# A change to a kernel

A Trainium2 kernel in Tile. Each change is traced through the code before it is run; then its result is given, and at the end why.

## The inputs

From the reference program:

~~~python
D_MODEL = 1024
BATCH = 1
SEQ = 512
DEPTH = 1
ATT_PATTERNS = ((128, 1), (512, 4), (2048, 16))
ATT_GROUPS = len(ATT_PATTERNS)
ATT_HEADS = 8
ATT_HEAD_DIM = 64
ATT_WIDTH = ATT_HEADS * ATT_HEAD_DIM
ATT_BLOCK = 128
RWKV_WIDTH = D_MODEL
RWKV_HEAD_DIM = 64
RWKV_HEADS = RWKV_WIDTH // RWKV_HEAD_DIM
DECAY_LORA = 64
AAA_LORA = 64
GATE_LORA = 160
D_FF = 2816
CONV_WIDTH = 3
N_BRANCHES = 2
ATT_IN = ATT_GROUPS * 3 * ATT_WIDTH
RWKV_IN = 3 * RWKV_WIDTH + DECAY_LORA + AAA_LORA + GATE_LORA
GATE_IN = N_BRANCHES * D_MODEL
N_IN = ATT_IN + RWKV_IN + GATE_IN
RMS_EPS = 1e-6
GN_EPS = 64e-5
kernel_name = 'hybrid_dilated_attn_rwkv7_convffn_adaln'
_drawn_inputs = setup_inputs
def setup_inputs(seed: int = 0) -> dict:
    key = jax.random.key(seed)
    ks = iter(jax.random.split(key, 32))
    f32 = jnp.float32
    L, D, C = DEPTH, D_MODEL, RWKV_WIDTH
    def nrm(shape, scale):
        return jax.random.normal(next(ks), shape, f32) * scale
    ramp = (jnp.arange(C, dtype=f32) / (C - 1)) ** 0.85
    inputs = {}
    inputs['x'] = nrm((BATCH, SEQ, D), 1.0)
    inputs['c'] = nrm((BATCH, D), 1.0)
    inputs['w_ada'] = nrm((L, D, 6 * D), 0.3 * D ** -0.5)
    inputs['b_ada'] = nrm((L, 6 * D), 0.02)
    inputs['norm1_w'] = 1.0 + nrm((L, D), 0.05)
    inputs['w_in'] = nrm((L, D, N_IN), D ** -0.5)
    inputs['b_gate'] = nrm((L, GATE_IN), 0.1)
    inputs['mu_shift'] = jax.random.uniform(next(ks), (L, RWKV_IN), f32)
    inputs['w0'] = -6.5 + 5.0 * ramp + nrm((L, C), 0.1)
    inputs['w2'] = nrm((L, DECAY_LORA, C), 0.1 * DECAY_LORA ** -0.5)
    inputs['a0'] = nrm((L, C), 0.1)
    inputs['a2'] = nrm((L, AAA_LORA, C), AAA_LORA ** -0.5)
    inputs['g2'] = nrm((L, GATE_LORA, C), GATE_LORA ** -0.5)
    inputs['k_k'] = 0.85 + nrm((L, C), 0.05)
    inputs['k_a'] = 1.0 + nrm((L, C), 0.05)
    inputs['r_k'] = nrm((L, RWKV_HEADS, RWKV_HEAD_DIM), 0.1)
    inputs['lnx_w'] = 1.0 + nrm((L, C), 0.05)
    inputs['lnx_b'] = nrm((L, C), 0.02)
    inputs['w_att_out'] = nrm((L, ATT_WIDTH, D), ATT_WIDTH ** -0.5)
    inputs['w_rwkv_out'] = nrm((L, C, D), C ** -0.5)
    inputs['w_o'] = nrm((L, D, D), D ** -0.5)
    inputs['norm2_w'] = 1.0 + nrm((L, D), 0.05)
    inputs['w_up'] = nrm((L, D, 2 * D_FF), D ** -0.5)
    inputs['conv_w'] = nrm((L, CONV_WIDTH, 2 * D_FF), CONV_WIDTH ** -0.5)
    inputs['conv_b'] = nrm((L, 2 * D_FF), 0.02)
    inputs['w_down'] = nrm((L, D_FF, D), D_FF ** -0.5)
    inputs['norm_f_w'] = 1.0 + nrm((D,), 0.05)
    return inputs
def setup_inputs(seed=0):
    import zlib
    import numpy as np
    out = dict(_drawn_inputs(seed))
    spreads = {}
    factors = {'b_ada': 3.007,
     'norm1_w': 5.862,
     'b_gate': 8.0,
     'w2': 64.0,
     'a0': 8.0,
     'k_k': 200.0,
     'k_a': 7.638,
     'lnx_w': 200.0,
     'lnx_b': 200.0,
     'norm2_w': 29.544,
     'conv_b': 64.0,
     'w0': 6.216}
    for name, (base, spread) in spreads.items():
        noise = np.random.default_rng([zlib.crc32(name.encode()), seed]).standard_normal(out[name].shape)
        drawn = base * np.exp(spread * noise) if base else spread * noise
        out[name] = __import__('jax').numpy.asarray(drawn.astype(out[name].dtype))
    for name, factor in factors.items():
        out[name] = (out[name] * factor).astype(out[name].dtype)
    return out
~~~

## The kernel

This version passes the check below. Parts that the changes do not touch are left out, as marked.

~~~python
import heapq
import math
from contextlib import ExitStack
import concourse.bass as bass
import concourse.tile as tile
from concourse import mybir
from concourse._compat import with_exitstack
from concourse.masks import make_identity
F32 = mybir.dt.float32
F32R = mybir.dt.float32r
AF = mybir.ActivationFunctionType
ALU = mybir.AluOpType
AX = mybir.AxisListType
PSUM = bass.MemoryType.PSUM
DRAM = bass.MemoryType.DRAM
P = 128
S = 512
D = 1024
KD = D // P
NT = S // P
FF = 2816
NFF = FF // P
# ... lines 23 to 35 left out
        self.eng, self.us, self.fn, self.prio, self.take, self.give = eng, us, fn, prio, take, give
        self.lag, self.name, self.marks = lag, name, marks
        self.left, self.at, self.users, self.uid = 0, 0.0, [], 0
class Plan:
# ... lines 40 to 50 left out
    def join(self, deps, give=(), marks=()):
        return self.add("NO", 0.0, lambda: None, deps, give=give, marks=marks)
    def run(self):
# ... lines 54 to 60 left out
        done = 0
        while events:
            now = events[0][0]
            while events and events[0][0] <= now + 1e-9:
                _, kind, _, t = heapq.heappop(events)
# ... lines 66 to 97 left out
C_, E_, W_, V_, I_, M_, S_, U_ = 0.0, 1.0, 2.0, 200.0, 200.15, 220.0, 1.0, 10.0
class Late:
    pool = None
    def tile(self, *a, **kw):
        return self.pool.tile(*a, **kw)
class Layer:
# ... lines 104 to 110 left out
    def n(self, s):
        self.uid += 1
        return f"{s}_{self.uid}"
# ... lines 114 to 116 left out
    def mm(self, out, lhsT, rhs, start, stop):
        return self.nc.tensor.matmul(out, lhsT, rhs, start=start, stop=stop)
    def tr(self, out, in_, start=True, stop=True):
        self.nc.tensor.matmul(
            out, in_, self.ident[: in_.shape[0], : in_.shape[0]],
            is_transpose=True, start=start, stop=stop,
        )
    def gemm(self, out, lh, rh, kt, first=True, last=True):
        for k in range(kt):
# ... lines 126 to 129 left out
            self.mm(out, al, bh, False, last and k == kt - 1)
# ... lines 131 to 143 left out
    def halves_w(self, kt, n, pool=None, tag="w", **kw):
        size = max(1024, kt * n)
        hl = []
        for x in ("hi", "lo"):
            t = (pool or self.wp).tile([P, size], F32R, tag=tag + x, name=self.n(tag + x), **kw)
            hl.append(t[:, : kt * n].rearrange("p (k f) -> p k f", k=kt))
        return hl
    def split_w(self, raw, lo_eng=None, pool=None, tag="w", **kw):
        kt, n = raw.shape[1], raw.shape[2]
        hl = self.halves_w(kt, n, pool, tag, **kw)
        self.nc.scalar.copy(hl[0], raw)
        (lo_eng or self.nc.vector).tensor_tensor(hl[1], raw, hl[0], op=ALU.subtract)
        return hl
# ... lines 157 to 195 left out
    def vec_cols(self, b, items, pool, psum, take, deps=(), marks=()):
        nc, pl = self.nc, self.pl
        d, r, loads = {}, 0, []
        for name, v, nrow in items:
# ... lines 200 to 207 left out
        def load():
# ... lines 209 to 215 left out
        def turn():
            d["ps"] = psum()
            self.tr(d["ps"][:, :r], d["rows"][:r])
        prio = W_ + self.bodies
        t = pl.add("DMA", 0.4 * len(loads), load, deps, prio, lag=2.0, name="vec")
        t = pl.add("PE", 0.25, turn, [t], S_, take=(take,), name="vec")
        return pl.add("DVE", 0.25, lambda: nc.vector.tensor_copy(self.cols[:, b, :r], d["ps"][:, :r]), [t], E_,
                      give=(take,), name="vec", marks=marks)
    def vec_rest(self, pool, psum, take, deps):
        nc, cp, pl = self.nc, self.cp, self.pl
        add = lambda b, items: self.vec_cols(b, items, pool, psum, take, deps, ("att",))
# ... lines 227 to 233 left out
        def scaled(name, m, a):
            s = self.col[name]
            o = cp.tile([P, s.shape[1]], F32, name=self.n(name))
            todo.append((o, s, m, a))
            return o
        self.omu = scaled("mu", -1.0, 1.0)
        self.omu2 = scaled("mu2", -1.0, 1.0)
        self.w0h = scaled("w0", 0.5, 0.0)
        self.a0h = scaled("a0", 0.5, 0.0)
        self.kkn = scaled("k_k", -1.0, 0.0)
        self.kkh = scaled("k_k", 0.5, 0.0)
        self.kah = scaled("k_a", 0.5, 0.0)
        self.kao = scaled("k_a", -0.5, 1.0)
        self.bgh = scaled("b_gate", 0.5, 0.0)
        def scale():
            for o, s, m, a in todo:
                nc.gpsimd.tensor_scalar(o, s, m, a, op0=ALU.mult, op1=ALU.add)
        self.vec1 = pl.add("POOL", 1.5, scale, [t], M_, name="vec", marks=("att",))
# ... lines 252 to 261 left out
    def ada_rest(self):
        nc, pl = self.nc, self.pl
        self.ada2 = {}
        end = []
        for part, name in ((2, "gt1"), (3, "sh2"), (4, "sc2"), (5, "gt2")):
            d, prev = {}, None
            for k in range(KD):
                def load(k=k, d=d, part=part):
                    d["raw", k] = self.accp.tile([P, D], F32, tag="araw", name=self.n("araw"), bufs=2)
                    nc.sync.dma_start(d["raw", k], self.w_ada[0][k * P : (k + 1) * P, part * D : (part + 1) * D])
# ... lines 272 to 278 left out
                prio = W_ + self.bodies + 10
                t = pl.add("DMA", 1.6, load, [self.wide], prio, take=("araw2",), lag=2.2, name="ada")
                prev = pl.add("DVE", 1.3 if k else 0.75, step, [t, prev], prio, take=() if k else ("acc2",),
                              give=("araw2",), lag=3.0 if k == KD - 1 else 0.0, name="ada")
                yield
            if name in ("sh2", "sc2"):
                self.ada2[name] = self.cp.tile([P, KD], F32, name=name)
                def cols(d=d):
                    d["ps"] = self.aps.tile([P, 256], F32, tag="po", name=self.n("ada"), bufs=2)
                    for j in range(KD):
                        self.mm(d["ps"][:, j : j + 1], d["acc"][:, j * P : (j + 1) * P], self.ones[:, :1], j == 0, j == KD - 1)
                def biased(d=d, part=part, name=name):
                    nc.vector.tensor_tensor(self.ada2[name], d["ps"][:, :KD],
                                            self.col["b_ada"][:, part * KD : part * KD + KD], op=ALU.add)
                t = pl.add("PE", 1.8, cols, [prev], S_, take=("po",), give=("acc2",), name="ada")
                end.append(pl.add("DVE", 0.2, biased, [t], E_, give=("po",), marks=("att",), name="ada"))
            else:
                self.ada2[name] = self.dr.tile([1, D], F32, name=name + "_d")
                def row(d=d, part=part):
                    d["row"] = self.accp.tile([1, D], F32, tag="row", name=self.n("row"), bufs=1)
                    nc.sync.dma_start(d["row"], self.b_ada[:, part * D : (part + 1) * D])
                t0 = pl.add("DMA", 0.3, row, [prev], W_ + self.bodies, take=("row",), lag=2.0, name="ada")
                for q in range(4):
                    def rows(q=q, d=d):
                        d["ps", q] = self.aps.tile([P, 256], F32, tag="po", name=self.n("ada"), bufs=2)
                        self.mm(d["ps", q][:1, :], self.ones[:, :1], d["acc"][:, q * 256 : q * 256 + 256], True, True)
                    def biased(q=q, d=d):
                        sl = d["row"][:, q * 256 : q * 256 + 256]
                        nc.vector.tensor_tensor(sl, d["ps", q][:1, :], sl, op=ALU.add)
                    t1 = pl.add("PE", 0.5, rows, [prev], S_, take=("po",), give=("acc2",) if q == 3 else (), name="ada")
                    t0 = pl.add("DVE", 0.4, biased, [t0, t1], E_, give=("po",), name="ada")
                end.append(pl.add("DMA", 0.3, lambda d=d, name=name: nc.sync.dma_start(self.ada2[name], d["row"]), [t0],
                                  W_ + self.bodies, give=("row",), lag=2.0, marks=("att",), name="ada"))
        self.g2c = self.cp.tile([P, KD], F32, name="g2c")
        self.ada_end = pl.add("DVE", 0.15, lambda: nc.vector.scalar_tensor_tensor(
            self.g2c, self.ada2["sc2"], 1.0, self.col["norm2_w"], op0=ALU.add, op1=ALU.mult), end + [self.vec1], M_,
            marks=("att",), name="ada")
    def norm_T(self, xn, n, hi, lo, g, b, pool, psp):
        nc = self.nc
        for kq in range(0, KD, 4):
            ps = psp("tr")
            for k in range(kq, kq + 4):
                self.tr(ps[:, (k - kq) * P : (k - kq + 1) * P], xn[:, k * P : (k + 1) * P])
            for k in range(kq, kq + 4):
                t = pool.tile([P, P], F32, tag="hf", name=self.n("hf"))
                nc.vector.tensor_scalar(
                    t, ps[:, (k - kq) * P : (k - kq + 1) * P], g[:, k : k + 1], b[:, k : k + 1],
                    op0=ALU.mult, op1=ALU.add,
                )
                sl = slice(n * P, (n + 1) * P)
                nc.scalar.copy(hi[:, k, sl], t)
                nc.gpsimd.tensor_tensor(lo[:, k, sl], t, hi[:, k, sl], op=ALU.subtract)
    def begin(self):
# ... lines 332 to 334 left out
        two = "raw w mm sp acc ht wvraw attT sc sm pr pts pt po araw2 acc2 px k gg y ld psb".split()
        self.pl = Plan(**{x: 1 for x in one}, **{x: 2 for x in two}, uv=2, araw=10, ekraw=4)
# ... lines 337 to 339 left out
        self.lw = rp.tile([P, S], F32R, name="lw")
        self.la = rp.tile([P, S], F32R, name="la")
        self.sg0h = rp.tile([P, S], F32R, name="sg0h")
        self.sg0l = rp.tile([P, S], F32R, name="sg0l")
        self.sg1 = rp.tile([96, S], F32R, name="sg1")
    def start(self):
        nc, tc, pl, cp = self.nc, self.tc, self.pl, self.cp
        self.hhi = self.hp.tile([P, KD, S], F32R, name="hhi")
        self.hlo = self.hp.tile([P, KD, S], F32R, name="hlo")
        es = self.att_ctx = ExitStack()
        self.ek = es.enter_context(tc.tile_pool(name="ek", bufs=1, reuse_waits="tile"))
        self.ap = es.enter_context(tc.tile_pool(name="ap", bufs=1, reuse_waits="tile"))
        self.wk = es.enter_context(tc.tile_pool(name="awk", bufs=2, reuse_waits="tile"))
        self.aps, self.accp, self.awl = [Late() for _ in range(3)]
        first, self.acc_ctx = ExitStack(), ExitStack()
        sx = first.enter_context(tc.tile_pool(name="sx", bufs=1, side="right", reuse_waits="tile"))
        sp = first.enter_context(tc.tile_pool(name="stps", bufs=1, space=PSUM, reuse_waits="tile"))
        psp = lambda s, tag="sp", bufs=2: sp.tile([P, 512], F32, tag=tag, name=self.n(s), bufs=bufs)
        D_ = lambda us, fn, deps=(), prio=W_, **kw: pl.add("DMA", us, fn, deps, prio, marks=("start",), **kw)
        pe = lambda us, fn, deps, prio=S_, **kw: pl.add("PE", us, fn, deps, prio, marks=("start",), **kw)
        dve = lambda us, fn, deps, prio=E_, **kw: pl.add("DVE", us, fn, deps, prio, marks=("start",), **kw)
        sca = lambda us, fn, deps, prio=E_, **kw: pl.add("ACT", us, fn, deps, prio, marks=("start",), **kw)
        pool = lambda us, fn, deps, prio=E_, **kw: pl.add("POOL", us, fn, deps, prio, marks=("start",), **kw)
        vec = self.vec_cols(0, [("c", self.c[0], 8), ("b_ada", self.b_ada[0], 48), ("norm1_w", self.norm1_w[0], 8)],
                            sx, lambda: psp("vec"), "sp", (), ("start",))
        wm = {}
        def warm():
            if not wm:
                wm["ps"] = psp("warm", "early3", 1)
            self.mm(wm["ps"][:, :P], self.ident, self.ident, True, True)
        t = None
        for i in range(56):
            t = pe(2.05 if i == 0 else 0.45 if i < 8 else 0.23, warm, [t], 50.0, name="warm")
        xt, ready = {}, []
        for i in range(NT):
            s = {}
            def load(i=i):
                xt[i] = sx.tile([P, D], F32, name=f"xt{i}")
                nc.sync.dma_start(xt[i], self.x[0][i * P : (i + 1) * P, :])
            def square(i=i, s=s):
                s["ss"] = sx.tile([P, 1], F32, tag="ss", name=self.n("ss"), bufs=4)
                jk = self.hlo[:, 2 * i : 2 * i + 2, :].rearrange("p k s -> p (k s)")
                nc.scalar.activation(jk, xt[i], AF.Square, accum_out=s["ss"])
            def var(s=s):
                s["v"] = sx.tile([P, 1], F32, tag="vv", name=self.n("vv"), bufs=4)
                nc.vector.tensor_scalar(s["v"], s["ss"], 1.0 / D, RMS_EPS, op0=ALU.mult, op1=ALU.add)
            def root(s=s):
# ... lines 387 to 401 stand in the diff
        self.hk = []
        pms = {}
        vd = {}
# ... lines 405 to 412 stand in the diff
            for k in range(KD):
                def load(k=k, a=a, c0=c0, n=n):
                    a[k] = sx.tile([P, 512], F32, tag="araw", name=self.n("araw"), bufs=10)[:, : 2 * n]
                    nc.sync.dma_start(a[k].rearrange("p (x f) -> p x f", x=2),
                                      self.w_ada[0][k * P : (k + 1) * P, : 2 * D].rearrange("p (x f) -> p x f", x=2)
                                      [:, :, c0 * P : c0 * P + n])
                def step(k=k, a=a, n=n):
                    ck = self.col["c"][:, k : k + 1]
                    if k == 0:
                        a["acc"] = sx.tile([P, 512], F32, tag="acc", name=self.n("acc"), bufs=2)[:, : 2 * n]
                        nc.vector.tensor_scalar(a["acc"], a[k], ck, 0.0, op0=ALU.mult, op1=ALU.add)
                    else:
                        nc.vector.scalar_tensor_tensor(a["acc"], a[k], ck, a["acc"], op0=ALU.mult, op1=ALU.add)
                def direct(k=k, a=a, first=not straight, n=n):
                    if first:
                        a["ps"] = psp("ada")
                    for j in range(2 * n // P):
                        self.mm(a["ps"][:, j : j + 1], a[k][:, j * P : (j + 1) * P], self.col["c"][:, k : k + 1],
                                first and j == 0, False)
                t = D_(0.36 * (c1 - c0), load, prio=W_ + c, take=("araw",), lag=2.0, name="ada")
                if k in STRAIGHT[c]:
                    straight.append(pe((0.1, 0.5, 0.85)[c1 - c0], direct, [t, vec, *straight[-1:]], 0.4, take=() if straight else ("sp",),
                                       give=("araw",), name="ada"))
                else:
                    prev = dve((0.68 if k else 0.5) if c1 - c0 == 2 else 0.4, step, [t, prev, vec], 1.5, take=() if k else ("acc",), give=("araw",), name="ada")
            def cols(a=a, n=n, first=not straight):
                if first:
                    a["ps"] = psp("ada")
                m = 2 * n // P
                for j in range(m):
                    self.mm(a["ps"][:, j : j + 1], a["acc"][:, j * P : (j + 1) * P], self.ones[:, :1], first and j == 0, j == m - 1)
            def biased(a=a, c0=c0, c1=c1):
                sl, ba, m = slice(c0, c1), self.col["b_ada"], c1 - c0
                nc.vector.tensor_tensor(self.sh1[:, sl], a["ps"][:, :m], ba[:, sl], op=ALU.add)
                nc.vector.tensor_tensor(self.g1c[:, sl], a["ps"][:, m : 2 * m], ba[:, KD + c0 : KD + c1], op=ALU.add)
                nc.vector.scalar_tensor_tensor(self.g1c[:, sl], self.g1c[:, sl], 1.0, self.col["norm1_w"][:, sl],
# ... lines 449 to 470 stand in the diff
                w["raw"] = self.ek.tile([P, 2, 512], F32, tag="raw", name=self.n("raw"), bufs=4)
                for j in range(2):
                    nc.sync.dma_start(
                        w["raw"][:, j, :].rearrange("p (a f) -> p a f", a=2),
                        self.w_in[0][(2 * c + j) * P : (2 * c + j + 1) * P, :1024].rearrange("p (a f) -> p a f", a=2)
                        [:, :, :256])
            def rows_hi(w=w):
                w["w"] = [self.wp.tile([P, 2, 512], F32R, tag="w" + x, name=self.n("w" + x)) for x in ("hi", "lo")]
                nc.scalar.copy(w["w"][0], w["raw"])
            def rows_lo(w=w):
                nc.vector.tensor_tensor(w["w"][1], w["raw"], w["w"][0], op=ALU.subtract)
            def v_load(c=c, w=w):
                w["v"] = self.ek.tile([P, 2, 256], F32, tag="wvraw", name=self.n("wvraw"), bufs=2)
                nc.sync.dma_start(w["v"], self.w_in[0][2 * c * P : (2 * c + 2) * P, 1024:1280].rearrange(
                    "(k p) f -> p k f", p=P))
            def v_hi(c=c, w=w):
                if c == 0:
                    v_tiles()
                nc.scalar.copy(vd["w"][0][:, 2 * c : 2 * c + 2], w["v"])
            def v_lo(c=c, w=w):
                nc.vector.tensor_tensor(vd["w"][1][:, 2 * c : 2 * c + 2], w["v"], vd["w"][0][:, 2 * c : 2 * c + 2],
                                        op=ALU.subtract)
            t = D_(1.5, rows, prio=W_ + c + 0.5, take=("ekraw",), lag=2.0, name="rows")
            t = sca(1.07, rows_hi, [t], 2.0, take=("w",), name="rows hi")
            wt = dve(1.25, rows_lo, [t], 2.0, give=("ekraw",), name="rows lo")
            t = D_(0.75, v_load, prio=W_ + c + 0.5, take=("wvraw",), lag=2.0, name="v rows")
# ... lines 497 to 517 stand in the diff
            def out(e=e):
                dst = self.early[e // 2][:, e % 2, :]
                if e < 2:
                    nc.scalar.activation(dst, pms[e], AF.Copy, scale=-0.125)
                else:
                    nc.vector.tensor_copy(dst, pms[e])
            self.early_t.append((sca if e < 2 else dve)(0.65, out, [prods[e - 4]], take=(f"qk{e // 2}1",) if e % 2 == 0 else (),
                                                        name="early"))
        self.v_first = vd
        def close():
            first.close()
            self.aps.pool = es.enter_context(tc.tile_pool(name="aps", bufs=2, space=PSUM, reuse_waits="tile"))
            self.awl.pool = es.enter_context(tc.tile_pool(name="awl", bufs=1, reuse_waits="tile"))
            self.accp.pool = self.acc_ctx.enter_context(tc.tile_pool(name="accp", bufs=1, side="right", reuse_waits="tile"))
        self.wide = pl.add("NO", 0, close, [t for t in pl.tasks if "start" in t.marks], name="wide")
    def masks(self):
        nc = self.nc
        self.m0 = m0 = self.ap.tile([P, 256], F32, name="m0")
        self.m12 = m12 = self.ap.tile([P, 256], F32, name="m12")
        nc.gpsimd.memset(m0, 0.0)
        nc.gpsimd.memset(m12, 0.0)
        sel = nc.gpsimd.affine_select
        sel(out=m0[:, :P], in_=m0[:, :P], compare_op=ALU.is_ge, fill=BIG, base=0,
            pattern=[[1, P]], channel_multiplier=-1)
        for m in (m0[:, P:], m12[:, :P], m12[:, P:]):
            sel(out=m, in_=m, compare_op=ALU.is_ge, fill=BIG, base=0,
                pattern=[[-1, P]], channel_multiplier=1)
    def share_rows(self):
# ... lines 546 to 551 left out
        for r, c in ((slice(0, 32), 0), (slice(32, 64), 32), (slice(64, P), 0)):
            nc.gpsimd.tensor_copy(h[r], one(r, c))
        for x in self.share:
            for r, c in ((slice(0, 64), 64), (slice(64, P), 0)):
# ... lines 556 to 563 left out
    def hT(self, k):
        return self.hhi[:, k, :], self.hlo[:, k, :]
    def v_unit(self, d, b, k, prio, deps, marks=()):
        nc, pl = self.nc, self.pl
        def prod():
            if k == 0:
                d["pm", b] = self.mmp("v")
            hi, lo = d["w"]
            hh, hl = self.hT(k)
            for q in range(2):
                tok = slice((b + q) * P, (b + q + 1) * P)
                for x, (a, w) in enumerate(((hh, hi), (hl, hi), (hh, lo))):
                    self.mm(d["pm", b][:, q * 256 : q * 256 + 256], a[:, tok], w[:, k, :],
                            q == 0 and k == 0 and x == 0, q == 1 and k == KD - 1 and x == 2)
        t = d["unit", b] = pl.add("PE", 0.74, prod, [*deps, d.get(("unit", b))], U_ + prio, take=("mm",) if k == 0 else (),
                                  name="v", marks=marks)
        return t
# ... lines 581 to 588 left out
    def attention(self):
        nc, tc, pl = self.nc, self.tc, self.pl
# ... lines 591 to 598 left out
        sca = lambda us, fn, deps, prio=E_, **kw: pl.add("ACT", us, fn, deps, prio, **kw)
# ... lines 600 to 602 left out
        def proj_T(g, part, hf):
            tag = f"qk{part}{g}"
            d, ts = {}, []
            for i in range(2):
                tick()
                t, b = self.body(tag, self.w_in[0][:, g * 1536 + part * 512 + hf * 256 + i * P :][:, :P], KD, "mm",
                                 lambda: self.mmp("qk"), self.hT)
                def out(i=i, b=b):
# ... lines 611 to 615 left out
                    if part == 0:
                        nc.scalar.activation(dst, src, AF.Copy, scale=-0.125)
# ... lines 618 to 620 left out
                t = (dve if part else sca)(us, out, [t] + ts[-1:] + ([self.wide] if g != 1 else []),
                                           take=(tag,) if i == 0 else (), give=("mm",), name=tag)
                ts.append(t)
            return lambda: d["t"], pl.join(ts)
        def proj_V(hf):
# ... lines 626 to 628 left out
            for q in range(2):
                def load(q=q):
# ... lines 631 to 633 left out
                def hi(q=q):
                    if q == 0:
                        d["w"] = [self.ek.tile([P, 2048], F32R, tag="wv" + x, name=self.n("wv"), bufs=1).rearrange(
                            "p (k f) -> p k f", k=KD) for x in ("hi", "lo")]
                    nc.scalar.copy(d["w"][0][:, 4 * q : 4 * q + 4], d["raw", q])
                def lo(q=q):
                    k4 = slice(4 * q, 4 * q + 4)
                    nc.vector.tensor_tensor(d["w"][1][:, k4], d["raw", q], d["w"][0][:, k4], op=ALU.subtract)
                t = pl.add("DMA", 1.6, load, (), W_ + o_, take=("wvraw",), lag=2.2, name="v")
                t = sca(1.06, hi, [t, prev], W_ + o_, take=("wv",) if q == 0 else (), name="v hi")
                d["lo", q] = prev = dve(1.25, lo, [t], W_ + o_, give=("wvraw",), name="v lo")
            return d
        def proj_V12(hf):
            d, los = {}, []
            o_ = self.bodies = self.bodies + 1
            for c in range(4):
                def load(c=c):
# ... lines 651 to 656 left out
                def hi(c=c):
                    if c == 0:
                        lo4 = [self.ek.tile([P, 2048], F32R, tag="wv" + x, name=self.n("wvlo"), bufs=1).rearrange(
                            "p (k f) -> p k f", f=512) for x in ("hi", "lo")]
                        d["lo"] = [lo4[c // 2][:, 2 * (c % 2) : 2 * (c % 2) + 2] for c in range(4)]
                    d["hi", c] = self.ek.tile([P, 2, 512], F32R, tag="raw", name=self.n("wvhi"), bufs=4)
                    nc.scalar.copy(d["hi", c], d["raw", c])
                def lo(c=c):
                    nc.vector.tensor_tensor(d["lo"][c], d["raw", c], d["hi", c], op=ALU.subtract)
                t = pl.add("DMA", 1.6, load, (), W_ + o_, take=("wvraw",), lag=2.2, name="v12")
                t = sca(1.06, hi, [t] + los[-1:], W_ + o_, take=("ekraw", "wv") if c == 0 else ("ekraw",), name="v12 hi")
                los.append(dve(1.25, lo, [t], W_ + o_, give=("wvraw",), name="v12 lo"))
            outs, prev = [], None
            for b in range(4):
                tick()
                o_ = self.bodies = self.bodies + 1
                tok = slice(b, S, 4)
                t = None
                for k in range(KD):
                    for j in range(3):
                        def unit(b=b, k=k, j=j, tok=tok):
                            if k + j == 0:
                                d["pm", b] = self.mmp("v")
                            wh, wl = d["hi", k // 2][:, k % 2, :], d["lo"][k // 2][:, k % 2, :]
                            hh, hl = self.hT(k)
                            x, w = ((hh, wh), (hl, wh), (hh, wl))[j]
                            self.mm(d["pm", b], x[:, tok], w, k + j == 0, k == KD - 1 and j == 2)
                        t = pe(0.237, unit, [t, los[k // 2] if j == 0 else None], U_ + o_,
# ... lines 685 to 690 left out
            pl.join([t], give=("wv", "ekraw", "ekraw", "ekraw", "ekraw"))
            return lambda: d["v"], pl.join(outs)
        def attend(gi, hf, order, blocks, width, mask, V, ready, prio):
            last, pos, scs, got = {0: [], 1: []}, {}, [], []
            S0, E0 = S_ + prio, E_ + prio
            for n, i, new, end in order:
                d = {"sc": {}, "pr": {}}
# ... lines 698 to 713 left out
                def exp(h, n=n, d=d, wd=wd, hd=hd):
                    d["pr"][h] = wk.tile([P, 256], F32, tag="pr", name=self.n("pr"))
                    nc.scalar.activation(d["pr"][h][:, :wd], d["sm", h][:, :wd], AF.Exp,
                                         bias=stt[gi][:, n, 0, hd(h) : hd(h) + 1], scale=-1.0,
                                         accum_out=stt[gi][:, n, 1, hd(h) : hd(h) + 1])
                def turn(d=d, wd=wd):
                    d["pt"] = self.aps.tile([P, 2, 256], F32, tag="pt", name=self.n("pt"), bufs=2)
                    for h in range(2):
                        for j in range(0, wd, P):
                            self.tr(d["pt"][:, h, j : j + P], d["pr"][h][:, j : j + P],
                                    h == 0 and j == 0, h == 1 and j == wd - P)
# ... lines 725 to 727 left out
                def values(n=n, i=i, d=d, new=new, end=end):
                    if new:
                        pos[n] = self.aps.tile([P, 256], F32, tag="po", name=self.n("po"), bufs=2)
                    vs = V(n)
                    for j, v in enumerate(vs):
                        for h in range(2):
                            c0 = i * P + h * 64
                            self.mm(pos[n][h * 64 : h * 64 + 64, i * P : i * P + P], v[:, c0 : c0 + 64],
                                    d["pts"][:, h, j * P : (j + 1) * P], new and j == 0, end and j == len(vs) - 1)
# ... lines 737 to 742 left out
                sc = pe(0.5 if gi == 0 else 0.85, scores, [ready(i), self.wide], S0, take=("sc", "sc"), name="sc",
                        marks=() if gi else ("long",))
                scs.append(sc)
                prs = []
                for h in range(2):
                    t = dve(0.51 if wd == 256 else 0.37, lambda h=h, stat=stat: stat(h), [sc], E0, take=("sm",), give=("sc",),
                            name="stat")
                    prs.append(sca(0.7 if wd == 256 else 0.58, lambda h=h, exp=exp: exp(h), [t], E0, take=("pr",), give=("sm",),
                                   name="exp"))
                stats[gi].extend(prs)
                t = pe(0.46 * wd / 256, turn, prs, S0, take=("pt",), give=("pr", "pr"), name="pt")
# ... lines 754 to 767 left out
        def pack(q, k, i, room, deps, take):
            d, ts = {}, []
            def hi(h):
                if h == 0:
                    d["t"] = room()
                qp, kh, _ = d["t"]
                r, x = slice(64 * h, 64 * h + 64), slice(64 - 64 * h, 128 - 64 * h)
                nc.scalar.copy(qp[h][r], q()[r, i])
                nc.scalar.copy(kh[h][r], k()[r, i])
                nc.scalar.copy(kh[h][x], k()[r, i])
            def lo(h):
                qp, kh, kl = d["t"]
                r, x = slice(64 * h, 64 * h + 64), slice(64 - 64 * h, 128 - 64 * h)
                nc.vector.tensor_tensor(qp[h][x], q()[r, i], qp[h][r], op=ALU.subtract)
                nc.vector.tensor_tensor(kl[h][r], k()[r, i], kh[h][r], op=ALU.subtract)
                nc.vector.tensor_tensor(kl[h][x], k()[r, i], kh[h][r], op=ALU.subtract)
# ... lines 784 to 806 left out
        for hf in range(2):
# ... lines 808 to 826 left out
            def blk0(i, h, n, hf=hf):
                lo = max(0, n - 1) * P
                qp, kh, kl = packs[hf, i][0]()
                return [(qp[h][:, n * P : (n + 1) * P], x[h][:, lo : lo + 256], 0) for x in (kh, kl)]
            vd = vds[hf]
            vt = [vd["out", 0], vd["out", 2]]
            last, _ = attend(0, hf, order0, blk0, lambda n: 256 if n else 128, lambda: self.m0,
                             lambda n, vd=vd: [vd["v"][:, b, :] for b in range(max(0, n - 1), n + 1)],
# ... lines 835 to 845 left out
        for hf in range(2):
            (q1, a), (k1, b) = proj_T(1, 0, hf), proj_T(1, 1, hf)
            (q2, c), (k2, e) = proj_T(2, 0, hf), proj_T(2, 1, hf)
            v12, vt = proj_V12(hf)
            def blk12(i, h, n, q1=q1, k1=k1, q2=q2, k2=k2):
                sl, rows = slice(n * P, (n + 1) * P), slice(64 * h, 64 * h + 64)
                return [(q1()[rows, i, sl], k1()[rows, i, sl], 0), (q2()[rows, i, sl], k2()[rows, i, sl], P)]
            ready = pl.join([a, b, c, e, vt, m2])
            last, sc = attend(1, hf, order12, blk12, lambda n: 256, lambda: self.m12,
# ... lines 855 to 857 left out
        for _ in ada:
            pass
        heads = pl.add("POOL", 3.0, self.share_rows, sc, E_, take=("qk02", "qk12"), name="heads")
        def pre():
            self.acc_ctx.close()
            pp = self.pp.pool = self.pre_ctx.enter_context(
                tc.tile_pool(name="pp", bufs=1, side="right", reuse_waits="tile"))
# ... lines 865 to 902 left out
        for gi in range(2):
            d = {}
            def turn(gi=gi, d=d):
                d["ps"] = self.aps.tile([P, S], F32, tag="pt", name=self.n("pe"), bufs=2)
                for n in range(4):
                    self.tr(d["ps"][:8, n * P : (n + 1) * P], shares[gi][1][:, n, :], n == 0, n == 3)
            def hi(gi=gi, d=d):
                nc.scalar.copy(self.share[gi][:8], d["ps"][:8])
            def lo(gi=gi, d=d):
                nc.vector.tensor_tensor(self.share[gi][32:40], d["ps"][:8], self.share[gi][:8], op=ALU.subtract)
# ... lines 913 to 915 left out
        for i in range(4):
            d = {}
            def turn(gi, i=i, d=d):
                d["w", gi] = self.aps.tile([P, S], F32, tag="pt", name=self.n("pw"), bufs=2)
                self.mm(d["w", gi], self.heads[:, i * P : (i + 1) * P], self.share[gi], True, True)
            def scale(gi, i=i, d=d):
# ... lines 922 to 932 left out
    def rwkv(self, tail):
        nc, tc, pl = self.nc, self.tc, self.pl
# ... lines 935 to 937 left out
        def open_():
            self.att_ctx.close()
            pool = lambda st, room, name, bufs=1, **kw: setattr(
                room, "pool", st.enter_context(tc.tile_pool(name=name, bufs=bufs, reuse_waits="tile", **kw)))
# ... lines 942 to 986 left out
        nc, pl = self.nc, self.pl
# ... lines 988 to 1007 left out
    def weights(self, name, d, src, kt, make, prio, deps=(), take=(), buf=()):
        nc, pl = self.nc, self.pl
        n = src.shape[1]
        us = kt * n / 1000
        def load():
            d["raw"] = self.load_w(src, kt, n)
        def hi():
            d["w"] = make()
            nc.scalar.copy(d["w"][0], d["raw"])
        def lo():
            nc.vector.tensor_tensor(d["w"][1], d["raw"], d["w"][0], op=ALU.subtract)
# ... lines 1019 to 1021 left out
    def shift(self, t, pm, mu, omu, out, take=(), give=(), rows=P, name="shift", deps=()):
        nc, pl = self.nc, self.pl
# ... lines 1024 to 1033 left out
    def lora(self):
        nc, pl, pp = self.nc, self.pl, self.pp
        col = self.lora_w
        sub = lambda *a: nc.vector.tensor_tensor(*a, op=ALU.subtract)
        def gate(c0, n, mu, omu, tb):
# ... lines 1039 to 1047 left out
            def hi():
                if n == P:
                    nc.scalar.copy(self.sg0h, d["t"])
                else:
                    nc.scalar.copy(self.sg1[:32, :], d["t"])
                    nc.scalar.copy(self.sg1[64:96, :], d["t"])
            def lo():
                sub(*((self.sg0l, d["t"], self.sg0h) if n == P else (self.sg1[32:64, :], d["t"], self.sg1[:32, :])))
# ... lines 1056 to 1074 left out
        nc, pl = self.nc, self.pl
# ... lines 1076 to 1084 left out
    def pair(self, g, i):
        nc, pl = self.nc, self.pl
# ... lines 1087 to 1097 left out
        sca = lambda us, fn, deps, prio=V, **kw: pl.add("ACT", us, fn, deps, prio, **kw)
# ... lines 1099 to 1102 left out
        def halves(t, x):
# ... lines 1104 to 1141 left out
        fb = sca(0.75, lambda: act(put("fb", lambda: t512("kkn")), d["fk"], AF.Identity, scale=ch(self.kkh),
                                   bias=ch(self.kkh)), [ta], take=("fb",))
# ... lines 1144 to 1160 left out
        at = [gr["room"]] if g else []
# ... lines 1162 to 1179 left out
        pl.join([kr, br], give=("ein",))
        pl.join([ar, br], give=("k",))
        def norm():
# ... lines 1183 to 1195 left out
        def turn(q):
            pt = d["pt", q] = self.psx("pt")
            for cc in range(4):
                self.tr(pt[:, cc * P : (cc + 1) * P], d["bk"][:, 4 * q + cc, :], cc == 0, cc == 3)
# ... lines 1200 to 1207 left out
        pl.join([rr, gpt], give=("cs",))
# ... lines 1209 to 1215 left out
        pl.join([rr, rk], give=("k",))
# ... lines 1217 to 1243 left out
        d["vd"] = shifted(u, lambda b=b: b["pm"], 2, deps=[gr["room"]], out=lambda: put("v", lambda: gp.tile([P, S], F32, tag="v",
# ... lines 1245 to 1258 left out
    def inverse(self, g):
        nc, pl, pp, gr = self.nc, self.pl, self.ip, self.grp[g]
        prs = self.prs[g]
        d = {}
        I = I_ + (0.1, 0.2, 0.5, 0.6)[g]
        dve = lambda us, fn, deps, prio=I, **kw: pl.add("DVE", us, fn, deps, prio, **kw)
        sca = lambda us, fn, deps, prio=I, **kw: pl.add("ACT", us, fn, deps, prio, **kw)
# ... lines 1266 to 1286 left out
        def scaled():
            lt = d["lt"]
            nc.vector.tensor_tensor(lt, lt, d["rn"].unsqueeze(2).to_broadcast([P, 32, 32]), op=ALU.mult)
# ... lines 1290 to 1355 left out
        copy = (nc.vector.tensor_copy, nc.scalar.copy)
# ... lines 1357 to 1364 left out
    def inverse16(self, g):
        nc, pl, pp, gr = self.nc, self.pl, self.ip, self.grp[g]
        prs = self.prs[g]
        d = {}
        I = I_ + (0.1, 0.2, 0.5, 0.6)[g]
        dve = lambda us, fn, deps, prio=I, **kw: pl.add("DVE", us, fn, deps, prio, **kw)
        sca = lambda us, fn, deps, prio=I, **kw: pl.add("ACT", us, fn, deps, prio, **kw)
# ... lines 1372 to 1376 left out
        part = lambda t, c, n: d[t][:, c : c + 16 * n].rearrange("p (y n) -> p y n", n=n)
# ... lines 1378 to 1398 left out
        def scaled():
            t = d["lt"][:, :512].rearrange("p (j i) -> p j i", i=16)
            l = d["l"] = part("lt", 512, 16)
            nc.vector.scalar_tensor_tensor(l, t[:, :16], a0(), t[:, 16:], op0=ALU.mult, op1=ALU.add)
            nc.vector.tensor_tensor(l, l, d["rn"][:, :16].unsqueeze(2).to_broadcast([P, 16, 16]), op=ALU.mult)
# ... lines 1404 to 1488 left out
        copy = (nc.vector.tensor_copy, nc.scalar.copy)
# ... lines 1490 to 1497 left out
    def chain(self, g):
        nc, pl, cw = self.nc, self.pl, self.cw
        prs, gr = self.prs[g], self.grp[g]
        ps = lambda s, **kw: self.cps.tile([P, 512], F32, tag=s, name=self.n(s), **kw)
# ... lines 1502 to 1504 left out
        T_ = 150.0 if g < 3 else 0.03
        pe = lambda us, fn, deps, prio=C_, **kw: pl.add("PE", us, fn, deps, prio, **kw)
        sca = lambda us, fn, deps, prio=C_, **kw: pl.add("ACT", us, fn, deps, prio, **kw)
# ... lines 1508 to 1512 left out
        def values(c):
            for n, i, x in ((0, 0, 0), (0, 1, 0), (1, 1, 1), (1, 0, 1)):
                r = 64 * (i ^ x)
                self.mm(d["u"][r : r + 64, n * P : n * P + P], prs[i]["v"][:, (c + x) * C : (c + x + 1) * C], self.cen,
                        n == 0, n == 1)
# ... lines 1518 to 1610 left out
        fin, after = [], []
# ... lines 1612 to 1652 left out
        for x in range(2):
            def turn(x=x):
                ys["p", x] = py = ps("t")
                for t in range(4):
                    self.tr(py[:, t * P : (t + 1) * P], yts[t][:, x, :], t == 0, t == 3)
# ... lines 1658 to 1676 left out
        pl.join(fin, give=("yts",))
        gr["all"] = [pl.join([self.prev_chain], give=(f"gp{g % 2}",))] + all_
    def norm(self, yts, t, deps, T_):
        nc, pl, cw = self.nc, self.pl, self.cw
# ... lines 1681 to 1689 left out
        def scale():
# ... lines 1691 to 1699 left out
        self.nc.vector.tensor_tensor(lo, src, hi, op=ALU.subtract)
# ... lines 1701 to 1703 left out
        self.nc.scalar.activation(t, pg, AF.Tanh, bias=self.bgh[:, m : m + 1], scale=0.5)
    def gates(self, opened):
        nc = self.nc
        self.p, self.pt = {}, {}
        def load(m):
# ... lines 1709 to 1723 left out
    def load_part(self, src, hi, lo, pool, deps, prio):
        nc, pl = self.nc, self.pl
        d = {}
        def load():
# ... lines 1728 to 1740 left out
    def att_parts(self, q, opened):
        nc, pl = self.nc, self.pl
        d = {}
        def load():
# ... lines 1745 to 1752 left out
        pl.join(t, give=("raw",))
# ... lines 1754 to 1764 left out
    def rwkv_ahead(self, opened):
        nc, pl = self.nc, self.pl
# ... lines 1767 to 1782 left out
        self.ahead.append(self.body("pr", self.rwkv_w(2), KD, "psb", lambda: self.psb("pr"),
                                    lambda k: (self.yhi[:, k, :], self.ylo[:, k, :]), late=[opened, *parts[:6]],
                                    last=KD - 2, weights=third)[1])
# ... lines 1786 to 1788 left out
    def rwkv_out(self, mpool, wpool, psp):
# ... lines 1790 to 1793 left out
        late, ahead, prod = KD - 2, self.ahead, self.rwkv_prod
# ... lines 1795 to 1802 left out
        for m in range(KD):
            w, pr = [ahead[0][x] for x in ("w", "pm")]
# ... lines 1805 to 1815 left out
    def tok_gemm(self, pt, n, xk, w, ks, kt, halves=(0, 1)):
        sl = slice(n * P, (n + 1) * P)
        for k in ks:
            xh, xl = xk(k)
            wh, wl = w[k]
# ... lines 1821 to 1826 left out
    def row_w(self, src, k, **kw):
        hi, lo = self.split_w(self.load_w(src[k * P : (k + 1) * P, :], 1, D), **kw)
        return hi[:, 0, :], lo[:, 0, :]
    def load_wo(self, pool, k):
        hl = []
        for x in ("hi", "lo"):
            hl.append(pool.tile([P, D], F32R, name=f"wo{x}{k}", tag=f"wo{x}{k}"))
# ... lines 1834 to 1836 left out
    def mix_out(self, xp, hp2, tp, psx, psn):
# ... lines 1838 to 1843 left out
        for n in range(NT):
# ... lines 1845 to 1847 left out
            part = lambda ks, *hf: self.tok_gemm(
# ... lines 1849 to 1871 left out
            turn = lambda n=n, xn=xn: self.norm_T(xn, n, self.h2hi, self.h2lo, self.g2c, self.ada2["sh2"], tp, psn)
# ... lines 1873 to 1875 left out
    def up_prod(self, pu, w, c0, c1, ks=range(KD)):
# ... lines 1877 to 1916 left out
    def ffn_down(self, xp, op, psx):
# ... lines 1918 to 1924 left out
        last = NFF - 4
# ... lines 1926 to 1943 left out
        halves = [(nc.scalar, 0, 512), (nc.scalar, 512, 1024)]
        for n in range(NT):
# ... lines 1946 to 1952 left out
            for x, (hf, c0, c1) in enumerate(parts):
                cs, ps, add = slice(c0, c1), pt[n][hf][:, c0 - 512 * hf : c1 - 512 * hf], self.x1[n][:, c0:c1]
# ... lines 1955 to 1985 left out
        sl = slice(n * P, (n + 1) * P)
# ... lines 1987 to 2001 left out
    mm = ExitStack()
# ... lines 2003 to 2051 left out
def kernel(**inputs):
# ... lines 2053 to 2059 left out
    for name in _INS:
        a = _np.ascontiguousarray(inputs[name])
        arrays[f"in_{name}_dram"] = a
        args.append(nc.dram_tensor(f"in_{name}_dram", a.shape, _mybir.dt.from_np(a.dtype), kind="ExternalInput").ap())
    outs = []
    for i, (shape, dtype) in enumerate(_OUTS):
        dt = _mybir.dt.from_np(_np.dtype(dtype))
        outs.append(nc.dram_tensor(f"out_{i}_dram", shape, dt, kind="ExternalOutput").ap())
# ... lines 2068 to 2071 left out
~~~

## The check

Each version is built for the chip and then run in the instruction-level simulator with its race detector on. The run must end, and the outputs must be finite and agree with the reference within bounds. A version can fail by a data race, a semaphore race, a deadlock, NaN or inf, wrong values, a read of memory that it has not written, or a refusal by the build. The simulator fills memory that was never written with NaN and refuses most reads of bytes that still belong to an earlier tile. Tile gives a tile its slot at its first write; tiles of one tag take their slots in the order in which the code first writes them, while other ready work may be reordered; a deadlock over slots is found when the kernel is built.

## Change 1, to the kernel above

~~~diff
--- before.py
+++ after.py
@@ -387,15 +387,15 @@
                 s["r"] = sx.tile([P, 1], F32, tag="rs", name=self.n("rs"), bufs=4)
                 nc.gpsimd.tensor_tensor(s["r"], s["v"], self.mhalf, op=ALU.pow)
             def norm(i=i, s=s):
-                if i < 2:
+                if i < 3:
                     nc.vector.tensor_scalar(xt[i], xt[i], s["r"], 0.0, op0=ALU.mult, op1=ALU.add)
                 else:
                     nc.scalar.activation(xt[i], xt[i], AF.Copy, scale=s["r"])
-            t = D_(1.4, load, lag=2.0, name="x")
+            t = D_(1.4, load, prio=W_ + (0.6 if i > 1 else 0.0), lag=2.0, name="x")
             t = sca(1.25, square, [t])
             t = dve(0.15, var, [t])
             t = pool(0.8, root, [t])
-            ready.append(dve(0.75, norm, [t]) if i < 2 else sca(1.1, norm, [t]))
+            ready.append(dve(0.75, norm, [t]) if i < 3 else sca(1.1, norm, [t]))
         for part in (lambda: self.consts_rest(), self.masks):
             pool(4.0, part, [t], M_, name="consts")
         self.g1c, self.sh1 = [cp.tile([P, KD], F32, name=x) for x in ("g1c", "sh1")]
@@ -405,8 +405,8 @@
         def v_tiles():
             vd["w"] = [self.ek.tile([P, 2048], F32R, tag="wv" + x, name=self.n("wv"), bufs=1).rearrange(
                 "p (k f) -> p k f", k=KD) for x in ("hi", "lo")]
-        prods, summed = [], None
-        STRAIGHT, PARTS = [(), (), (), ()], [(0, 2), (2, 4), (4, 6), (6, 8)]
+        last, halves, summed = [{} for _ in range(4)], [], None
+        STRAIGHT, PARTS = [(6, 7), (), (), ()], [(0, 2), (2, 4), (4, 6), (6, 8)]
         for c, (c0, c1) in enumerate(PARTS):
             a, n = {}, (c1 - c0) * P
             prev, straight = None, []
@@ -449,22 +449,39 @@
                                                op0=ALU.add, op1=ALU.mult)
             before, summed = summed, pe(0.9 if c1 - c0 == 2 else 0.5, cols, [prev, *straight[-1:]], 0.5, take=() if straight else ("sp",), give=("acc",), name="ada")
             gs = dve(0.4, biased, [summed], 0.5, give=("sp",), name="ada")
+            nh = 2 if c == 0 else 1
             for k in range(c0, c1):
-                d = {}
-                def turn(k=k, d=d):
-                    d["ps"] = psp("tr")
-                    for i in range(NT):
-                        self.tr(d["ps"][:, i * P : (i + 1) * P], xt[i][:, k * P : (k + 1) * P], i == 0, i == NT - 1)
-                def scaled(k=k, d=d):
-                    d["t"] = sx.tile([P, S], F32, tag="ht", name=self.n("ht"), bufs=2)
-                    nc.scalar.activation(d["t"], d["ps"], AF.Identity, scale=self.g1c[:, k : k + 1],
-                                         bias=self.sh1[:, k : k + 1])
-                def lo(k=k, d=d):
-                    nc.vector.tensor_tensor(self.hlo[:, k, :], d["t"], self.hhi[:, k, :], op=ALU.subtract)
-                t = pe(0.5, turn, ready + [summed if k == c1 - 1 and k > c0 else before], 2.0 + k, take=("sp",), name="turn")
-                t = sca(0.65, scaled, [t, gs], take=("ht",), give=("sp",), name="h")
-                t = sca(0.62, lambda k=k, d=d: nc.scalar.copy(self.hhi[:, k, :], d["t"]), [t], name="h hi")
-                self.hk.append(dve(0.7, lo, [t], 1.2, give=("ht",), name="h lo"))
+                done = []
+                for hf in range(nh):
+                    d, mine, m = {}, range(hf * NT // nh, (hf + 1) * NT // nh), S // nh
+                    def turn(k=k, d=d, mine=mine):
+                        d["ps"] = psp("tr")
+                        for i in mine:
+                            self.tr(d["ps"][:, (i - mine[0]) * P : (i - mine[0] + 1) * P], xt[i][:, k * P : (k + 1) * P],
+                                    i == mine[0], i == mine[-1])
+                    def scaled(k=k, d=d, m=m):
+                        d["t"] = sx.tile([P, S], F32, tag="ht", name=self.n("ht"), bufs=2)[:, :m]
+                        nc.scalar.activation(d["t"], d["ps"][:, :m], AF.Identity, scale=self.g1c[:, k : k + 1],
+                                             bias=self.sh1[:, k : k + 1])
+                    def hi_first(k=k, d=d, m=m, hf=hf):
+                        nc.scalar.activation(self.hhi[:, k, hf * m : (hf + 1) * m], d["ps"][:, :m], AF.Identity,
+                                             scale=self.g1c[:, k : k + 1], bias=self.sh1[:, k : k + 1])
+                    def hi(k=k, d=d):
+                        nc.scalar.copy(self.hhi[:, k, :], d["t"])
+                    def lo(k=k, d=d, m=m, hf=hf):
+                        sl = slice(hf * m, (hf + 1) * m)
+                        nc.vector.tensor_tensor(self.hlo[:, k, sl], d["t"], self.hhi[:, k, sl], op=ALU.subtract)
+                    t = pe(0.5 if nh == 1 else 0.28, turn, [ready[i] for i in mine] + [summed if k == c1 - 1 and k > c0 else before],
+                           2.0 + k + 0.1 * hf, take=("sp",), name="turn")
+                    if c == 0:
+                        th = sca(0.8 if nh == 1 else 0.5, hi_first, [t, gs], 0.9, name="h hi")
+                        t = sca(0.8 if nh == 1 else 0.5, scaled, [th], take=("ht",), give=("sp",), name="h")
+                    else:
+                        t = sca(0.65, scaled, [t, gs], take=("ht",), give=("sp",), name="h")
+                        th = t = sca(0.62, hi, [t], name="h hi")
+                    done.append((th, dve(0.7 if nh == 1 else 0.4, lo, [t], 1.2, give=("ht",), name="h lo")))
+                halves.append(done)
+                self.hk.append(done[0][1] if nh == 1 else pl.join([x for _, x in done]))
         for c in range(4):
             w = {}
             def rows(c=c, w=w):
@@ -497,21 +514,36 @@
             t = sca(0.6, v_hi, [t], 2.1, take=() if c else ("wv",), name="v hi")
             vt = dve(0.7, v_lo, [t], 2.1, give=("wvraw",), name="v lo")
             for k in (2 * c, 2 * c + 1):
-                def prod(k, e, w=w):
-                    if k == 0:
+                done = halves[k]
+                nh = len(done)
+                def prod(k, e, hf, part, w=w, nh=nh):
+                    if k == 0 and hf == 0 and part < 2:
                         pms[e] = psp("early", f"early{e}", 1)
+                    sl = slice(hf * S // nh, (hf + 1) * S // nh)
                     wh, wl = [x[:, k % 2, e * P : e * P + P] for x in w["w"]]
-                    hh, hl = self.hT(k)
-                    self.mm(pms[e], wh, hh, k == 0, False)
-                    self.mm(pms[e], wl, hh, False, False)
-                    self.mm(pms[e], wh, hl, False, k == KD - 1)
-                for e in range(4):
-                    t = pe(0.71, lambda k=k, e=e, prod=prod: prod(k, e), [wt, self.hk[k], *prods[-4:-3]], U_ + 0.1 * k + 0.01 * e,
-                           name="early")
-                    prods.append(t)
+                    hh, hl = [x[:, sl] for x in self.hT(k)]
+                    if part < 2:
+                        self.mm(pms[e][:, sl], wh, hh, k == 0 and hf == 0, False)
+                        self.mm(pms[e][:, sl], wl, hh, False, False)
+                    if part != 1:
+                        self.mm(pms[e][:, sl], wh, hl, False, k == KD - 1)
+                for hf, (th, tl) in enumerate(done):
+                    for e in range(4):
+                        go = lambda part, k=k, e=e, hf=hf, prod=prod: lambda: prod(k, e, hf, part)
+                        old = [t for x, t in last[e].items() if x == hf or nh == 1 or (k == 0 and x == 0)]
+                        pr = U_ + 0.1 * k + 0.01 * e + 0.04 * hf
+                        if c == 0:
+                            t = pe(0.48 / nh, go(1), [wt, th, *old], pr, name="early")
+                            t = pe(0.24 / nh, go(2), [t, tl], pr + 0.015, name="early")
+                        else:
+                            t = pe(0.71, go(0), [wt, tl, *old], pr, name="early")
+                        if nh == 1:
+                            last[e].clear()
+                        last[e][hf] = t
                 for b in (0, 2):
-                    self.v_unit(vd, b, k, 0.1 * k + (0.05 if k < KD - 1 else -0.05), [vt, self.hk[k]], ("start",))
-            pl.join(prods[-4:], give=("w",), marks=("start",))
+                    self.v_unit(vd, b, k, 0.1 * k + (0.05 if k < KD - 1 else -0.05), [vt, done[b // 2 if nh == 2 else 0][1]], ("start",))
+            prods = [t for x in last for t in x.values()]
+            pl.join(prods, give=("w",), marks=("start",))
         self.early = [self.wk.tile([P, 2, S], F32, tag=f"qk{part}1", name=f"early{part}", bufs=1) for part in range(2)]
         self.early_t = []
         for e in range(4):
~~~

### Trace

1. Hunks in order.
 - Norm: `xt[2]` moves from ScalarE to VectorE, and the loads of x2 and x3 get plan priority 2.6.
 - Setup: `STRAIGHT[0]` becomes `(6, 7)`, so `direct` feeds an `sp` PSUM tile. `prods` is replaced by `last` and `halves`.
 - Turn, scale and lo: chunks k = 0, 1 are split into two 256-token halves. These touch `sp`, `ht`, `hhi` and `hlo`, and `hi_first` is new.
 - Early products: they are split by half and by part over `early0..3`, with new dependencies, new `v_unit` dependencies and a new `w` give.

2. Norm. `i < 3` appears in both the body and the engine choice, so x2's body runs `nc.vector.tensor_scalar` under a `dve` task. The scalar is `s["r"]`, a [P,1] fp32 operand, legal on VectorE. `t` after the loop is still the root of i = 3. This closes.

3. `direct`, run by hand for c = 0, with n = 256 and four output columns.
 - k = 0..5 go to `step`, and `acc` is created at k = 0.
 - k = 6: `straight` is empty at the `def`, so `first` is True. It creates `a["ps"]` and takes `sp`; j = 0 starts and j = 1..3 do not.
 - k = 7: `straight` has one entry, so `first` is False and it adds.
 - `cols` has `first=not straight`, False, and no take. It adds `acc.T @ ones` to the same columns.
 - The PSUM page of the Trainium skill says that a starting matmul clears the bits of the whole bank on its quadrants, and that a later one overwrites where the bit is clear and adds where it is set. Columns 1..3 are therefore overwritten at k = 6 and added to afterwards.
 - Algebra: `a[k].T @ c[:, k]` is the term that `step` would have added, since `ck` is the same column. Both operands are fp32 in SBUF, with K = 128 and N = 1.
 - `cols` waits on `prev` (k = 5) and on `straight[-1:]` (k = 7), which waits on k = 6. `direct` waits on `vec`, which writes `col["c"]`. Values are right.

4. Resource counts. `sp` is taken once at k = 6 and given once by `biased`. `araw` is taken per load and given by either branch. `acc` is taken at k = 0 and given by `cols`. Balanced.

5. Can the two `sp` slots fill before `direct` gets one? Both halves of k = 0 depend only on `ready` and on `before`, which is None, and their readers wait for `gs`. If both took `sp` first, `gs` could never come.
 - The two turns of k = 1 wait on `summed`, so only the two of k = 0 matter.
 - The second half needs x2 and x3. The visible DMA priorities are 2.0 for x0, x1 and the eight c = 0 loads, 2.5 for rows and v, and 2.6 for x2 and x3.
 - With the written costs: x0 and x1 2.8, eight ada loads 5.76, rows 1.5, v 0.75, then x2. Counting about 1.2 for vec, the k = 6 load ends near 9.0 and is ready near 11. x2 ends near 13.4 and is usable after 15.
 - `direct` therefore takes its slot first, while the first half's turn holds the other. The vec slot was given back long before.
 - The plan's picking code is left out; this uses lower number first, as `warm` at 50.0 implies. No cycle on that reading.

6. Later groups. The turn of k = 2 waits on c = 0's `summed` and holds one slot until c = 1's `gs`; the turn of k = 3 waits on c = 1's `summed`. The k = 0 and 1 halves drain, because their `gs` is done. One slot remains for c = 1's `cols`. The same holds for k = 4 and k = 6.

7. Halves in `turn`. hf = 1: `mine` is range(2, 4), m = 256, and columns are (i − 2)·128, so 0..255 are written. Start comes at i = 2. `scaled` and `hi_first` read `[:, :256]`. `hhi` receives columns 256..511. No unwritten column is read. `ht` stays a [P, 512] tile with only `[:m]` used.

8. `hi_first` and `scaled` read the same PSUM with the same scale and bias, giving the rounded and the full value. `lo` subtracts them, as before. `scaled` depends on `th`, and only it gives `sp`. `lo` depends on `scaled`, hence on `th`. The reads stay inside the slot's life.

9. `square(i)` dumps junk into `hlo` chunks 2i, 2i+1. Could x3's junk land on a finished half? For k = 0, 1 the chunks belong to `square(0)`, which precedes `ready[0]`. `ready[0]` is in half 0's dependencies, but half 1's turn waits only for `ready[2]` and `ready[3]`. Half 1 of `lo` could in principle be emitted before `square(0)`. It also waits on `gs`, which does not wait for x0. x0 is loaded first in the plan, more than 10 µs ahead of x2, and its square is done before x2 lands. The order holds by the plan's priority, not by an edge. For k ≥ 2 `mine` covers all four tiles.

10. Early products, k = 0. For hf = 0, `go(1)` creates `pms[e]`, starts on columns 0..255 with wh·hh and adds wl·hh; `go(2)` adds wh·hl. For hf = 1, `old` picks x == 1 or (k == 0 and x == 0), so it waits for hf 0's last task. Its first matmul has start False on columns 256..511, whose bits hf 0's start cleared, so it overwrites. hf 0's columns keep their bits.
 - k = 1: each half waits on its own predecessor and both add.
 - k = 2: `nh` = 1, `old` holds both halves, the dict is cleared and `go(0)` does three full-width matmuls.
 - k = 7: stop is True on the last. `last[e]` then has one entry.

11. Data readiness. `go(1)` waits on `wt` and `th`, `go(2)` on `tl`. `v_unit` b = 0 reads tokens 0..255 with `done[0][1]`; b = 2 reads 256..511 with `done[1][1]`. For nh = 1 it uses `done[0][1]`. All covered.

12. `w` give. After c = 0 `prods` holds eight tasks, the k = 1 `go(2)` of each e and half, each behind its k = 0 one. After c = 3 it holds four in e order, so `prods[e - 4]` is `last[e]`. The comprehension's `t` has its own scope. The join for `hk[0]` and `hk[1]` covers both `lo` halves.

13. `warm` shares tag `early3`, one slot. Its 56 tasks cost about 16.2 µs plus interleaved real PE work, and e = 3's first product now comes near 16.5. Some warm matmuls may be written in the code after `pms[3]`'s first. They depend only on `ident` and on the warm tile, never on `pms[3]`, so they are ready work that may be placed ahead while `pms[3]` waits for the slot. The result is delay, not a cycle. This rests on the scheduler being free to reorder them.

14. Space. No tile grew and no tag was added.

15. Weighing. The riskiest places are the `sp` slot at `direct`, closed by the 2.6 priority of x2 and x3; the warm tile's late accessors; and hf = 1 writing `pms[e]` without a start, closed by `(k == 0 and x == 0)`. No certain fault appears, so a pass is expected, with a slot deadlock as the leading alternative.

Verdict before the run: it passes the check (chance of passing: 83 in 100).

### Result

The version deadlocked.

~~~text
DeadlockException: Deadlock detected!
Tile early_43_295 (needed by I-296, InstMatmult from kernel.py::118) is waiting for a slot of tag 'early3' of pool 'stps' (bufs=1); all of that tag's slots are held by warm_10_151.
Tile araw_90_551 (needed by I-552, InstDMACopy from kernel.py::416) is waiting for a slot of tag 'araw' of pool 'sx' (bufs=10); all of that tag's slots are held by araw_61_393, araw_63_403, araw_65_418, araw_68_430, araw_72_457, araw_74_464, araw_77_479, araw_80_493, araw_85_538, araw_88_544.
If the tiles on a line above must be live at the same time, raise bufs= for their tag or give some of them another tag.
  line 2100, in kernel: with _tile.TileContext(nc) as tc:
~~~

## Trying a fix

Step 13 met this fault but judged it delay: `early_43_295` needs the `early3` slot that `warm_10_151` holds while later-written `warm` matmuls remain. The full `araw` line is likely downstream. No warm matmul may follow `pms[3]`; ending them there costs early products no wait and PSUM no bank.

~~~diff
--- before.py
+++ after.py
@@ -365,4 +365,6 @@
         wm = {}
         def warm():
+            if 3 in pms:
+                return
             if not wm:
                 wm["ps"] = psp("warm", "early3", 1)
~~~

Once `prod` stores `pms[3]`, each remaining `warm` task writes nothing, so every accessor of the warm tile stands in the code before the first write of its successor and the slot can be released. `pms` is bound before the tasks are likely to run. No tile, tag or dependency is added, and skipped products feed nothing. The residual risk is that the `araw` line or the unwritten `square(0)` ordering hides a second fault; the `take`/`give` pairs make that less likely. Chance of passing: 88 in 100.

The patched version passed the check.

The pass bears out that the `warm` matmuls written after the first write of `pms[3]` were the fault. The patch cures it and adds no edge. It gives up the `warm` products still due then, though their tasks keep their written costs in the plan. The `take`/`give` pairs do not cover `square(0)`: half 1's `lo` still lacks an edge to it, a place to mend. The patched version was not run on a chip.

## Why change 1 failed

The rule that decides the case is that a tile gives back its slot after all its accessors, so the first write of the next tile in a one-slot tag waits for each of them, and under `tc.manual_schedule`, which this kernel's plan runs in, that wait holds up everything written after it on its engine. It is a rule of Tile, and the runs bear it out. Before the change the k = 0 product waited on `self.hk[0]`, hence on all four x tiles and `lo`, which likely kept it behind the last warm matmul.

On a chip. The build stops while the instructions are being ordered, so no program exists and nothing reaches a chip.

The trace in hindsight. Step 13 went wrong. It found the shared tag and the late warm matmuls, then closed with "ready work that may be placed ahead while `pms[3]` waits for the slot. The result is delay, not a cycle." That assumed the scheduler would lift a later access to the old tile past the blocked first write of its successor. The step itself says the point "rests on" this freedom, yet step 15 still forecast a pass.

The printed code showed an ordering held by no edge: `go(1)` waits on `wt`, `th` and `*old`, none of which waits for the warm-up. The earlier protection was likely one of timing alone.

Step 15 did list the warm tile's late accessors among the riskiest places, but it gave no edge or rule that closed them. The `sp` cycle, which it listed beside them, is not in the message. Its lines are the same in the patched version, which built.

To carry over. When a change moves the first write of a tile earlier, or an access to an older tile of its tag later, count the tag's slots. Check that an explicit dependency, or the code itself, places every access to enough older tiles before that write to free a slot. Where `tc.manual_schedule` fixes the engine's order and no slot comes free without an accessor written after that first write on the same engine, treat it as a build deadlock, even when it looks ready.
